# A change to a kernel

A Trainium2 kernel in Tile for eight cores. Each change is traced through the code before it is run; then its result is given, and at the end why.

## The inputs

From the reference program:

~~~python
D_MODEL = 1024
BATCH = 1
SEQ = 1024
DEPTH = 1
N_MIXERS = 2
N_META = 16
FOX_HEADS = 16
FOX_HEAD_DIM = D_MODEL // FOX_HEADS
FOX_Q_BLOCK = 128
HGRN_EXPAND = 128
HGRN_HEADS = D_MODEL // HGRN_EXPAND
HGRN_DK = HGRN_EXPAND
HGRN_DV = D_MODEL // HGRN_HEADS
HGRN_CHUNK = 64
FFN_HIDDEN = -(-8 * D_MODEL // (3 * 256)) * 256
N_FOX = (DEPTH + N_MIXERS - 1) // N_MIXERS
N_HGRN = DEPTH // N_MIXERS
EPS = 1e-6
kernel_name = "fox_hgrn2_interleaved_meta_trunk"
_drawn_inputs = setup_float32
def setup_float32(seed: int = 0) -> dict:
    key = jax.random.key(0)
    ks = jax.random.split(key, 18)
    D = D_MODEL
    nrm = lambda k, shape, fan: jax.random.normal(k, shape, jnp.float32) * fan ** -0.5
    gain = lambda k, shape: 1.0 + 0.02 * jax.random.normal(k, shape, jnp.float32)
    return {
        "x": jax.random.normal(ks[0], (BATCH, SEQ, D), jnp.float32),
        "meta_tokens": jax.random.normal(ks[1], (N_META, D), jnp.float32),
        "attn_norm": gain(ks[2], (DEPTH, D)),
        "ffn_norm": gain(ks[3], (DEPTH, D)),
        "final_norm": gain(ks[4], (D,)),
        "fox_w_in": nrm(ks[5], (N_FOX, D, 4 * D + FOX_HEADS), D),
        "fox_b_f": jax.random.uniform(ks[6], (N_FOX, FOX_HEADS), jnp.float32, 1.0, 4.0),
        "fox_q_norm": gain(ks[7], (N_FOX, FOX_HEAD_DIM)),
        "fox_k_norm": gain(ks[8], (N_FOX, FOX_HEAD_DIM)),
        "fox_w_out": nrm(ks[9], (N_FOX, D, D), D),
        "hgrn_w_in": nrm(ks[10], (N_HGRN, D, 4 * D), D),
        "hgrn_lower_bounds": 0.1 * jax.random.normal(ks[11], (DEPTH, D), jnp.float32),
        "hgrn_g_norm": gain(ks[12], (N_HGRN, HGRN_DV)),
        "hgrn_w_out": nrm(ks[13], (N_HGRN, D, D), D),
        "ffn_w_in": nrm(ks[14], (DEPTH, D, 2 * FFN_HIDDEN), D),
        "ffn_w_out": nrm(ks[15], (DEPTH, FFN_HIDDEN, D), FFN_HIDDEN),
    }
def setup_float32(seed=0):
    import zlib
    import numpy as np
    out = dict(_drawn_inputs(seed))
    spreads = {}
    factors = {'meta_tokens': 3.561,
     'attn_norm': 8.0,
     'ffn_norm': 4.117,
     'final_norm': 2.873,
     'fox_q_norm': 8.0,
     'fox_k_norm': 8.0}
    for name, (base, spread) in spreads.items():
        noise = np.random.default_rng([zlib.crc32(name.encode()), seed]).standard_normal(out[name].shape)
        drawn = base * np.exp(spread * noise) if base else spread * noise
        out[name] = __import__('jax').numpy.asarray(drawn.astype(out[name].dtype))
    for name, factor in factors.items():
        out[name] = (out[name] * factor).astype(out[name].dtype)
    return out
def setup_inputs():
    return {k: jnp.asarray(v).astype(jnp.bfloat16) for k, v in setup_float32(0).items()}
~~~

## The kernel

This version passes the check below. Lines that stand in the diff are not repeated here, as marked.

~~~python
import concourse.bass as bass
import concourse.tile as tile
from concourse import mybir
BF, F16, F32 = mybir.dt.bfloat16, mybir.dt.float16, mybir.dt.float32
ACT = mybir.ActivationFunctionType
ALU = mybir.AluOpType
AX = mybir.AxisListType
D = 1024
KT = 8
NT = 8
HID = 2816
HB = 22
EPS = 1e-6
NA = 69
CS = 16.0
def input_shard_spec():
    return {}
def kernel(tc, ins, outs):
    nc = tc.nc
    pid = nc.sync.partition_id()
    x = ins["x"][0]
    meta = ins["meta_tokens"]
    w_in = ins["fox_w_in"][0]
    out = outs[0][0]
    cpool = tc.sbuf_pool(name="const", bufs=1)
# ... lines 26 to 41 stand in the diff
        xm = cp.tile([16, D], BF, name="xm")
        nc.scalar.dma_start(out=xm[:], in_=meta[:, :])
        gqk = cp.tile([64, 2], BF, name="gqk")
# ... lines 45 to 50 stand in the diff
            nc.sync.dma_start(out=wraw[:, :, s * 128:(s + 1) * 128],
                              in_=w_src[:, :, s, bass.ds(pid * 128, 128)])
        load_x(nc.sync, 2, 2)
        nc.sync.dma_start(
            out=wraw[:, :, 512:514],
            in_=w_in[:, bass.ds(pid * 2 + 4 * D, 2)].rearrange("(kt p) n -> p kt n", p=128))
        bfb = cp.tile([128, 2], BF, name="bfb")
        nc.sync.dma_start(out=bfb[:], in_=ins["fox_b_f"][0:1, bass.ds(pid * 2, 2)].broadcast_to([128, 2]))
        load_x(nc.sync, 4, 2)
        load_x(nc.sync, 6, 2)
        wfi_src = ins["ffn_w_in"][0].rearrange("(kt p) n -> p kt n", p=128)
        wfo_src = ins["ffn_w_out"][0].rearrange("(b p) n -> p b n", p=128)
        wo_src = ins["fox_w_out"][0].rearrange("(kt p) n -> p kt n", p=128)
        wfi, wfo, wo = {}, [], []
# ... lines 65 to 84 stand in the diff
        xown = cp.tile([128, D], BF, name="xown")
        nc.sync.dma_start(out=xown[:], in_=x[bass.ds(pid * 128, 128), :])
        for b in range(4, HB, 4):
            load_wfi(b)
        gfin = cp.tile([128, D], BF, name="gfin")
        nc.sync.dma_start(out=gfin[:], in_=ins["final_norm"].rearrange("(o n) -> o n", o=1).broadcast_to([128, D]))
        for b in range(0, HB, 4):
            load_rows(wfo_src, wfo, b, min(HB, b + 4))
        ones_f = cp.tile([128, 128], F32, name="ones_f")
        nc.gpsimd.memset(ones_f[:], 1.0)
        ident = cp.tile([128, 128], F16, name="ident")
        identb = cp.tile([128, 128], BF, name="identb")
        for t in (ident, identb):
            nc.gpsimd.affine_select(out=t[:], in_=ones_f[:], pattern=[[-1, 128]], compare_op=ALU.is_equal,
                                    fill=0.0, base=0, channel_multiplier=1)
        upper = cp.tile([128, 128], F32, name="upper")
        nc.gpsimd.affine_select(out=upper[:], in_=ones_f[:], pattern=[[1, 128]], compare_op=ALU.is_ge,
                                fill=0.0, base=0, channel_multiplier=-1)
        zero_f = cp.tile([128, 128], F32, name="zero_f")
        nc.gpsimd.memset(zero_f[:], 0.0)
        mqk = cp.tile([128, 128], BF, name="mqk")
        nc.gpsimd.affine_select(out=mqk[:], in_=zero_f[:], pattern=[[-1, 128]], compare_op=ALU.is_ge,
                                fill=-1e30, base=0, channel_multiplier=1)
        mkq = cp.tile([128, 128], BF, name="mkq")
        nc.gpsimd.affine_select(out=mkq[:], in_=zero_f[:], pattern=[[1, 128]], compare_op=ALU.is_ge,
                                fill=-1e30, base=0, channel_multiplier=-1)
        expo = cp.tile([128, 4], F32, name="expo")
        nc.gpsimd.memset(expo[:], -0.5)
        def rstd(out_ap, ss_ap, n, cols):
            p = ss_ap.shape[0]
            tmp = wk.tile([128, 4], F32, name="rs_tmp", tag="rs_tmp", bufs=4)
            nc.gpsimd.tensor_scalar(out=tmp[0:p, 0:cols], in0=ss_ap, scalar1=1.0 / n, scalar2=EPS, op0=ALU.mult, op1=ALU.add)
            nc.gpsimd.tensor_tensor(out=out_ap, in0=tmp[0:p, 0:cols], in1=expo[0:p, 0:cols], op=ALU.pow)
        g1 = cp.tile([128, KT], F32, name="g1")
        g2b = cp.tile([128, KT], BF, name="g2b")
        fbuf = cp.tile([128, 9, 2], F32, name="fbuf")
        nc.vector.memset(fbuf[:, 0, :], 1e4)
        logf = cp.tile([128, 9, 2], F32, name="logf")
        cneg = cp.tile([128, 9, 2], F32, name="cneg")
        vaug = cp.tile([128, 9, 130], BF, name="vaug")
        nc.vector.memset(vaug[:, :, 64:65], 1.0)
        qk = cp.tile([128, 9, 4, 72], F16, name="qk")
        nc.gpsimd.memset(qk[:, :, 0:2, 64:66], 0.0)
        nc.gpsimd.memset(qk[:, :, 0:2, 66:69], CS)
        nc.gpsimd.memset(qk[:, :, 2:4, 64:66], CS)
        kgain = cp.tile([128, 1], F32, name="kgain")
# ... lines 131 to 144 stand in the diff
        sig = cp.tile([128, 8, 128], F32, name="sig")
        obuf = cp.tile([128, 8, 128], BF, name="obuf")
# ... lines 147 to 155 stand in the diff
            r = wk.tile([128, 3], F32, name="r", tag="r", bufs=6)
            rstd(r[0:p, 0:1], ss[0:p, :], D, 1)
            nc.gpsimd.tensor_scalar(out=r[0:p, 1:2], in0=ss[0:p, :], scalar1=EPS / D, scalar2=EPS * EPS, op0=ALU.mult, op1=ALU.add)
# ... lines 159 to 178 stand in the diff
            nc.vector.reduce_sum(s4[0:p, :], sq[0:p], axis=AX.X)
            r4 = wk.tile([128, 4], F32, name="r4", tag="r4", bufs=3)
# ... lines 181 to 197 stand in the diff
            nc.scalar.activation(out=la[:, 0:n, :], in_=z, func=ACT.Abs)
# ... lines 199 to 205 stand in the diff
            for s in range(1, i + 1):
                a = max(lo - s, 0)
                shifts.append((a + s, a, i + 1 - s - a))
            for j, (o0, a, m) in enumerate(shifts):
                nc.tensor.matmul(pcv[:, o0:o0 + m, :], lhsT=ones_f[:], rhs=logf[:, a:a + m, :], start=False, stop=(j == len(shifts) - 1))
            cn = cneg[:, lo:i + 1, :]
            nc.vector.tensor_scalar(out=cn, in0=pcv[:, lo:i + 1, :], scalar1=-1.0 / CS, scalar2=None, op0=ALU.mult)
            for lv in range(3):
                kc = qk[:, lo:i + 1, 2:4, 66 + lv]
# ... lines 215 to 309 stand in the diff
            for i4 in range(4):
                i = 4 * c + i4
# ... lines 312 to 358 stand in the diff
            inc = cc.remote_dma_broadcast_einops(orow[:], oT[:].rearrange("p (s t) -> p s t", s=8), remote_sem=recv, rearrange="R p S t -> S p R t")
# ... lines 360 to 370 stand in the diff
                jk = wk.tile([128, 512], BF, name="jk2", tag="jk2", bufs=1)
                nc.scalar.activation(out=jk[:], in_=src[:, a, :], func=ACT.Square, accum_out=ss2[:, a:a + 1])
            st = wk.tile([128, 1], F32, name="st", tag="st", bufs=2)
            nc.vector.tensor_tensor(out=st[:], in0=ss2[:, 0:1], in1=ss2[:, 1:2], op=ALU.add)
            rr = wk.tile([128, 1], F32, name="rr", tag="rr", bufs=2)
            rstd(rr[:], st[:], D, 1)
            return rr
# ... lines 378 to 384 stand in the diff
        nc.vector.tensor_tensor(out=hfT[:], in0=pt[:].rearrange("p (k t) -> p k t", t=128),
                                in1=g2b[:].unsqueeze(2).broadcast_to([128, KT, 128]), op=ALU.mult)
# ... lines 387 to 413 stand in the diff
~~~

## The check

Each version is built for the chip and then run in the instruction-level simulator with its race detector on. The run must end, and the outputs must be finite and agree with the reference within bounds. A version can fail by a data race, a semaphore race, a deadlock, NaN or inf, wrong values, a read of memory that it has not written, or a refusal by the build. The simulator fills memory that was never written with NaN and refuses most reads of bytes that still belong to an earlier tile. Tile gives a tile its slot at its first write; tiles of one tag take their slots in the order in which the code first writes them, while other ready work may be reordered; a deadlock over slots is found when the kernel is built.

## Change 1, to the kernel above

~~~diff
--- before.py
+++ after.py
@@ -26,16 +26,15 @@
     work = tc.sbuf_pool(name="work", bufs=2)
     pp = tc.psum_pool(name="psum", bufs=1)
     with cpool as cp, work as wk, pp as ps:
-        def big():
-            return ps.tile([128, 2, 512], F32, name="big", tag="big", bufs=3)
-        def small(dt=F32):
-            n = 512 if dt == F32 else 1024
-            return ps.tile([128, n], dt, name="small", tag="small", bufs=2)
-        xg = [cp.tile([128, 4, D], BF, name="w8", tag="w8", bufs=14) for _ in range(2)]
+        def bank(dt=F32):
+            return ps.tile([128, 512 if dt == F32 else 1024], dt, name="bk", tag="bk", bufs=6)
+        xg = [cp.tile([128, 4, D], BF, name="w8", tag="w8", bufs=16) for _ in range(2)]
         xt = [xg[i // 4][:, i % 4, :] for i in range(NT)]
         def load_x(eng, i, n):
             eng.dma_start(out=xg[i // 4][:, i % 4:i % 4 + n, :],
                           in_=x[i * 128:(i + n) * 128, :].rearrange("(j p) d -> p j d", p=128))
+        warm = cp.tile([1, 1], F32, name="warm")
+        nc.vector.memset(warm[:], 1.0)
         load_x(nc.scalar, 0, 2)
         g12 = cp.tile([16, 128], BF, name="g12")
         nc.scalar.dma_start(out=g12[0:8, :], in_=ins["attn_norm"][0].rearrange("(kt p) -> kt p", p=128))
@@ -45,6 +44,7 @@
         nc.gpsimd.dma_start(out=gqk[:, 0:1], in_=ins["fox_q_norm"][0].rearrange("(p o) -> p o", o=1))
         nc.gpsimd.dma_start(out=gqk[:, 1:2], in_=ins["fox_k_norm"][0].rearrange("(p o) -> p o", o=1))
         nc.gpsimd.dma_start(out=g12[8:16, :], in_=ins["ffn_norm"][0].rearrange("(kt p) -> kt p", p=128))
+        nc.scalar.activation(out=warm[:], in_=warm[:], func=ACT.Ln)
         wraw = cp.tile([128, KT, 514], BF, name="wraw", tag="wraw_act")
         w_src = w_in[:, 0:4 * D].rearrange("(kt p) (s c) -> p kt s c", p=128, s=4)
         for s in range(4):
@@ -65,20 +65,22 @@
         def load_wfi(b):
             if b < 20:
                 for a, o in enumerate((0, HID)):
-                    t = cp.tile([128, KT, 512], BF, name="w8", tag="w8", bufs=14)
+                    t = cp.tile([128, KT, 512], BF, name="w8", tag="w8", bufs=16)
                     nc.sync.dma_start(out=t[:], in_=wfi_src[:, :, o + b * 128:o + b * 128 + 512])
                     for j in range(4):
                         wfi[a, b + j] = (t, j * 128)
                 return
-            t = cp.tile([128, KT, 512], BF, name="w8", tag="w8", bufs=14)
+            t = cp.tile([128, KT, 512], BF, name="w8", tag="w8", bufs=16)
             for a, o in enumerate((0, HID)):
                 nc.sync.dma_start(out=t[:, :, a * 256:(a + 1) * 256], in_=wfi_src[:, :, o + 20 * 128:o + 22 * 128])
                 for j in range(2):
                     wfi[a, 20 + j] = (t, a * 256 + j * 128)
         def load_rows(src, lst, b, e):
-            t = cp.tile([128, 4, D], BF, name="w8", tag="w8", bufs=14)
+            t = cp.tile([128, 4, D], BF, name="w8", tag="w8", bufs=16)
             nc.sync.dma_start(out=t[:, 0:e - b, :], in_=src[:, b:e, :])
             lst.extend((t, j) for j in range(e - b))
+        hT = [cp.tile([128, 4, D], BF, name="w8", tag="w8", bufs=16) for _ in range(2)]
+        hTm = cp.tile([128, KT, 16], BF, name="hTm")
         load_wfi(0)
         load_rows(wo_src, wo, 0, 4)
         load_rows(wo_src, wo, 4, 8)
@@ -131,14 +133,12 @@
         nc.gpsimd.memset(kgain[:], 1.0)
         wg = cp.tile([128, KT, 514], F16, name="wg", tag="wg_hy")
         def gains(k0, dst):
-            pt = small(BF)
+            pt = bank(BF)
             nc.tensor.transpose(pt[:, 0:16], g12[:], identb[0:16, 0:16])
             nc.vector.tensor_copy(dst[:], pt[:, k0:k0 + 8])
-        def scale_w():
+        def scale_w(c0, c1):
             for kt in range(KT):
-                nc.vector.tensor_scalar(out=wg[:, kt, :], in0=wraw[:, kt, :], scalar1=g1[:, kt:kt + 1], scalar2=None, op0=ALU.mult)
-            nc.vector.scalar_tensor_tensor(out=kgain[0:64, :], in0=gqk[:, 0:1], scalar=0.125, in1=gqk[:, 1:2], op0=ALU.mult, op1=ALU.mult)
-        hT = cp.tile([128, KT, 1040], BF, name="hT", tag="hT_every")
+                nc.vector.tensor_scalar(out=wg[:, kt, c0:c1], in0=wraw[:, kt, c0:c1], scalar1=g1[:, kt:kt + 1], scalar2=None, op0=ALU.mult)
         qT = [cp.tile([NA, 1024], F16, name=f"qT{h}", tag=f"qT{h}") for h in range(2)]
         kT = [cp.tile([NA, 1024], F16, name=f"kT{h}", tag=f"kT{h}") for h in range(2)]
         kTm = cp.tile([NA, 2, 16], F16, name="kTm")
@@ -147,9 +147,13 @@
         oT = cp.tile([128, 1024], BF, name="oT")
         st_ = {}
         def tile_of(i):
-            return (xm, 16, 1024) if i == 0 else (xt[i - 1], 128, (i - 1) * 128)
+            return (xm, 16) if i == 0 else (xt[i - 1], 128)
+        def xT(i, kt, n=1):
+            if i == 0:
+                return hTm[:, kt:kt + n, :]
+            return hT[kt // 4][:, kt % 4:kt % 4 + n, (i - 1) * 128:i * 128]
         def a_stat(i):
-            xx, p, t0 = tile_of(i)
+            xx, p = tile_of(i)
             junk = wk.tile([128, D], BF, name="junk", tag="junk", bufs=1)
             ss = wk.tile([128, 1], F32, name="ss", tag="ss", bufs=4)
             nc.scalar.activation(out=junk[0:p, :], in_=xx[0:p, :], func=ACT.Square, accum_out=ss[0:p, :])
@@ -159,20 +163,19 @@
             nc.gpsimd.tensor_scalar(out=r[0:p, 2:3], in0=r[0:p, 0:1], scalar1=-1.0, scalar2=None, op0=ALU.mult)
             st_["r", i] = r
         def a_transpose(i):
-            xx, p, t0 = tile_of(i)
-            bv = small(BF)[:].rearrange("p (k t) -> p k t", t=128)
+            xx, p = tile_of(i)
+            bv = bank(BF)[:].rearrange("p (k t) -> p k t", t=128)
             for kt in range(KT):
                 nc.tensor.transpose(bv[:, kt, 0:p], xx[0:p, kt * 128:(kt + 1) * 128], identb[0:p, 0:p])
-            nc.vector.tensor_copy(hT[:, 0:4, t0:t0 + p], bv[:, 0:4, 0:p])
-            nc.scalar.copy(hT[:, 4:8, t0:t0 + p], bv[:, 4:8, 0:p])
-        def a_proj(i):
-            xx, p, t0 = tile_of(i)
+            nc.vector.tensor_copy(xT(i, 0, 4), bv[:, 0:4, 0:p])
+            nc.scalar.copy(xT(i, 4, 4), bv[:, 4:8, 0:p])
+        def a_projqk(i):
+            p = tile_of(i)[1]
             r = st_["r", i]
-            pj = big()
-            for a, (c0, c1) in enumerate(((0, 384), (384, 514))):
-                for kt in range(KT):
-                    nc.tensor.matmul(pj[0:p, a, 0:c1 - c0], lhsT=hT[:, kt, t0:t0 + p], rhs=wg[:, kt, c0:c1], start=(kt == 0), stop=(kt == KT - 1))
-            pj4 = pj[0:p, 0, 0:256].rearrange("p (a d) -> p a d", d=64)
+            pj = bank()
+            for kt in range(KT):
+                nc.tensor.matmul(pj[0:p, 0:256], lhsT=xT(i, kt), rhs=wg[:, kt, 0:256], start=(kt == 0), stop=(kt == KT - 1))
+            pj4 = pj[0:p, 0:256].rearrange("p (a d) -> p a d", d=64)
             sq = wk.tile([128, 4, 64], F32, name="sq", tag="sq", bufs=2)
             nc.scalar.activation(out=sq[0:p], in_=pj4, func=ACT.Square)
             s4 = wk.tile([128, 4], F32, name="s4", tag="s4", bufs=3)
@@ -181,17 +184,23 @@
             tmp = wk.tile([128, 4], F32, name="rs_tmp", tag="rs_tmp", bufs=4)
             nc.gpsimd.tensor_scalar(out=tmp[0:p, :], in0=s4[0:p, :], scalar1=1.0 / 64, scalar2=r[0:p, 1:2], op0=ALU.mult, op1=ALU.add)
             nc.gpsimd.tensor_tensor(out=r4[0:p, :], in0=tmp[0:p, :], in1=expo[0:p, :], op=ALU.pow)
+            st_["p", i] = (pj4, r4)
+        def a_projv(i):
+            p = tile_of(i)[1]
+            r = st_["r", i]
+            pj = bank()
+            for kt in range(KT):
+                nc.tensor.matmul(pj[0:p, 0:258], lhsT=xT(i, kt), rhs=wg[:, kt, 256:514], start=(kt == 0), stop=(kt == KT - 1))
             nc.vector.tensor_scalar(out=vaug[0:p, i, :].rearrange("p (h d) -> p h d", d=65)[:, :, 0:64],
-                                    in0=pj[0:p, 0, 256:384].rearrange("p (h d) -> p h d", d=64), scalar1=r[0:p, 0:1], scalar2=None, op0=ALU.mult)
-            nc.vector.scalar_tensor_tensor(out=fbuf[0:p, i, :], in0=pj[0:p, 1, 128:130], scalar=r[0:p, 0:1], in1=bfb[0:p, :], op0=ALU.mult, op1=ALU.add)
+                                    in0=pj[0:p, 0:128].rearrange("p (h d) -> p h d", d=64), scalar1=r[0:p, 0:1], scalar2=None, op0=ALU.mult)
+            nc.vector.scalar_tensor_tensor(out=fbuf[0:p, i, :], in0=pj[0:p, 256:258], scalar=r[0:p, 0:1], in1=bfb[0:p, :], op0=ALU.mult, op1=ALU.add)
             if i:
-                nc.scalar.activation(out=sig[:, i - 1, :], in_=pj[0:p, 1, 0:128], func=ACT.Exp, scale=r[0:p, 2:3])
-            st_["p", i] = (pj4, r4)
+                nc.scalar.activation(out=sig[:, i - 1, :], in_=pj[0:p, 128:256], func=ACT.Exp, scale=r[0:p, 2:3])
         def a_norm(i):
             p = tile_of(i)[1]
             pj4, r4 = st_["p", i]
             nc.vector.tensor_tensor(out=qk[0:p, i, :, 0:64], in0=pj4, in1=r4[0:p, :].unsqueeze(2).broadcast_to([p, 4, 64]), op=ALU.mult)
-        def a_cumsum(lo, i):
+        def a_logf(lo, i):
             n = i + 1 - lo
             z = fbuf[:, lo:i + 1, :]
             la = wk.tile([128, 5, 2], F32, name="la", tag="la", bufs=2)
@@ -199,7 +208,8 @@
             nc.scalar.activation(out=la[:, 0:n, :], in_=la[:, 0:n, :], func=ACT.Exp, scale=-1.0)
             nc.scalar.activation(out=la[:, 0:n, :], in_=la[:, 0:n, :], func=ACT.Ln, bias=1.0)
             nc.vector.scalar_tensor_tensor(out=logf[:, lo:i + 1, :], in0=z, scalar=0.0, in1=la[:, 0:n, :], op0=ALU.min, op1=ALU.subtract)
-            pc = small()
+        def a_cumsum(lo, i):
+            pc = bank()
             pcv = pc[:, 0:18].rearrange("p (a h) -> p a h", h=2)
             nc.tensor.matmul(pcv[:, lo:i + 1, :], lhsT=upper[:], rhs=logf[:, lo:i + 1, :], start=True, stop=False)
             shifts = []
@@ -215,95 +225,97 @@
                 nc.vector.tensor_copy(kc, cn)
                 if lv < 2:
                     nc.vector.tensor_tensor(out=cn, in0=cn, in1=kc, op=ALU.subtract)
-        def a_qkT(lo):
-            if lo == 0:
-                pt = small(F16)
-                for h in range(2):
-                    nc.tensor.transpose(pt[0:NA, h * 16:(h + 1) * 16], qk[0:16, 0, 2 + h, 0:NA], ident[0:16, 0:16])
-                nc.vector.tensor_scalar(out=kTm[:].rearrange("p h t -> p (h t)"), in0=pt[0:NA, 0:32], scalar1=kgain[0:NA, :], scalar2=None, op0=ALU.mult)
-            g0 = 0 if lo == 0 else 512
+        def a_kTm():
+            nc.vector.scalar_tensor_tensor(out=kgain[0:64, :], in0=gqk[:, 0:1], scalar=0.125, in1=gqk[:, 1:2], op0=ALU.mult, op1=ALU.mult)
+            pt = bank(F16)
             for h in range(2):
-                for side in (0, 1):
-                    pt = small(F16)
-                    for j in range(4):
-                        ti = 1 + g0 // 128 + j
-                        nc.tensor.transpose(pt[0:NA, j * 128:(j + 1) * 128], qk[:, ti, side * 2 + h, 0:NA], ident[:])
-                    if side:
-                        nc.vector.tensor_scalar(out=kT[h][:, g0:g0 + 512], in0=pt[0:NA, 0:512], scalar1=kgain[0:NA, :], scalar2=None, op0=ALU.mult)
-                    else:
-                        nc.scalar.copy(qT[h][:, g0:g0 + 512], pt[0:NA, 0:512])
+                nc.tensor.transpose(pt[0:NA, h * 16:(h + 1) * 16], qk[0:16, 0, 2 + h, 0:NA], ident[0:16, 0:16])
+            nc.vector.tensor_scalar(out=kTm[:].rearrange("p h t -> p (h t)"), in0=pt[0:NA, 0:32], scalar1=kgain[0:NA, :], scalar2=None, op0=ALU.mult)
+        def a_qT(g, h):
+            pt = bank(F16)
+            for j in range(4):
+                nc.tensor.transpose(pt[0:NA, j * 128:(j + 1) * 128], qk[:, 1 + 4 * g + j, h, 0:NA], ident[:])
+            nc.scalar.copy(qT[h][:, g * 512:g * 512 + 512], pt[0:NA, 0:512])
+        def a_kT(g, h):
+            pt = bank(F16)
+            for j in range(4):
+                nc.tensor.transpose(pt[0:NA, j * 128:(j + 1) * 128], qk[:, 1 + 4 * g + j, 2 + h, 0:NA], ident[:])
+            nc.vector.tensor_scalar(out=kT[h][:, g * 512:g * 512 + 512], in0=pt[0:NA, 0:512], scalar1=kgain[0:NA, :], scalar2=None, op0=ALU.mult)
         def gate(g):
             s = sig[:, 4 * g:4 * g + 4, :]
             nc.scalar.activation(out=s, in_=s, func=ACT.Ln, bias=1.0)
             nc.scalar.activation(out=s, in_=s, func=ACT.Exp, scale=-1.0)
         def p1(h, c):
-            mx = wk.tile([128, 4], F32, name="mx", tag="mx", bufs=2)
-            mxm = wk.tile([128, 4], F32, name="mxm", tag="mxm", bufs=2)
-            pm = small()
+            mx = wk.tile([128, 4, 4], F32, name="mx", tag="mx", bufs=2)
+            pm = bank()
             for j in range(4):
                 i = 4 * c + j
                 nc.tensor.matmul(pm[:, j * 16:(j + 1) * 16], lhsT=qT[h][:, i * 128:(i + 1) * 128], rhs=kTm[:, h, :], start=True, stop=True)
-            nc.vector.reduce_max(mxm[:], pm[:, 0:64].rearrange("p (j k) -> p j k", k=16), axis=AX.X)
+            nc.vector.reduce_max(mx[:, :, 0], pm[:, 0:64].rearrange("p (j k) -> p j k", k=16), axis=AX.X)
+            yield
             for j in range(4):
                 i = 4 * c + j
-                b = big()
-                bf_ = b[:].rearrange("p a n -> p (a n)")
                 n = (i + 1) * 128
                 lq = qT[h][:, i * 128:(i + 1) * 128]
                 for a in range(0, n, 512):
                     e = min(n, a + 512)
-                    nc.tensor.matmul(bf_[:, a:e], lhsT=lq, rhs=kT[h][:, a:e], start=True, stop=e != n)
-                nc.tensor.matmul(bf_[:, n - 128:n], lhsT=identb[:], rhs=mqk[:], start=False, stop=True)
-                nc.vector.reduce_max(mx[:, j:j + 1], bf_[:, 0:n], axis=AX.X)
-            nc.vector.tensor_tensor(out=mx[:], in0=mx[:], in1=mxm[:], op=ALU.max)
+                    b = bank()
+                    nc.tensor.matmul(b[:, 0:e - a], lhsT=lq, rhs=kT[h][:, a:e], start=True, stop=e != n)
+                    if e == n:
+                        nc.tensor.matmul(b[:, e - a - 128:e - a], lhsT=identb[:], rhs=mqk[:], start=False, stop=True)
+                    nc.vector.reduce_max(mx[:, j, 1 + a // 512:2 + a // 512], b[:, 0:e - a], axis=AX.X)
+                    yield
+            m = wk.tile([128, 4], F32, name="m", tag="m", bufs=2)
+            nc.vector.reduce_max(m[:], mx[:, :, 0:2 + c], axis=AX.X)
             nm = wk.tile([128, 4, 2], F16, name="nm", tag="nm", bufs=2)
-            nc.vector.tensor_scalar(out=nm[:, :, 0], in0=mx[:], scalar1=-1.0 / CS, scalar2=None, op0=ALU.mult)
-            nc.vector.scalar_tensor_tensor(out=nm[:, :, 1], in0=mx[:], scalar=-1.0 / CS, in1=nm[:, :, 0], op0=ALU.mult, op1=ALU.subtract)
-            pt = small(F16)
+            nc.vector.tensor_scalar(out=nm[:, :, 0], in0=m[:], scalar1=-1.0 / CS, scalar2=None, op0=ALU.mult)
+            nc.vector.scalar_tensor_tensor(out=nm[:, :, 1], in0=m[:], scalar=-1.0 / CS, in1=nm[:, :, 0], op0=ALU.mult, op1=ALU.subtract)
+            yield
+            pt = bank(F16)
             for j in range(4):
                 nc.tensor.transpose(pt[64:66, j * 128:(j + 1) * 128], nm[:, j, :], ident[:])
             nc.vector.tensor_copy(qT[h][64:66, c * 512:(c + 1) * 512], pt[64:66, 0:512])
         def p2(h, c):
             v0 = 64 * h
-            po = small()
+            po = ps.tile([128, 512], F32, name="po", tag="po", bufs=2)
             pov = po[:].rearrange("p (i n) -> p i n", n=128)
-            def pv(j, w, q0, off):
-                kp = w.shape[0]
-                for i4 in range(q0 // 128, 4):
-                    nc.tensor.matmul(pov[:, i4, 0:65], lhsT=w[:, off + i4 * 128 - q0:off + i4 * 128 - q0 + 128],
-                                     rhs=vaug[0:kp, j, v0:v0 + 65], start=(j == 0 and i4 == 0), stop=(j == 4 * c + 3 and i4 == 3))
-            b = big()
-            nc.tensor.matmul(b[0:16, 0, :], lhsT=kTm[:, h, :], rhs=qT[h][:, c * 512:(c + 1) * 512], start=True, stop=True)
+            qc = qT[h][:, c * 512:(c + 1) * 512]
+            n_left = [14 + 16 * c]
+            def pv(parts):
+                for (j, w, q0, off) in parts:
+                    kp = w.shape[0]
+                    for i4 in range(q0 // 128, 4):
+                        n_left[0] -= 1
+                        nc.tensor.matmul(pov[:, i4, 0:65], lhsT=w[:, off + i4 * 128 - q0:off + i4 * 128 - q0 + 128],
+                                         rhs=vaug[0:kp, j, v0:v0 + 65], start=(j == 0 and i4 == 0), stop=(n_left[0] == 0))
+            b = bank()
+            nc.tensor.matmul(b[0:16, :], lhsT=kTm[:, h, :], rhs=qc, start=True, stop=True)
             pTm = wk.tile([16, 512], BF, name="pTm", tag="pTm", bufs=2)
-            nc.scalar.activation(out=pTm[:], in_=b[0:16, 0, :], func=ACT.Exp)
+            nc.scalar.activation(out=pTm[:], in_=b[0:16, :], func=ACT.Exp)
             todo = [[(0, pTm, 0, 0)]]
-            groups = [(j, j + 1) for j in range(0, 4 * c, 2)] + [(4 * c, 4 * c + 3), (4 * c + 1, 4 * c + 2)]
-            for grp in groups:
-                b = big()
-                bfl = b[:].rearrange("p a n -> p (a n)")
+            yield
+            for grp in [(j,) for j in range(4 * c + 1)] + [(4 * c + 1, 4 * c + 3), (4 * c + 2,)]:
+                b = bank()
                 off, parts = 0, []
+                pT = wk.tile([128, 512], BF, name="pT", tag="pT", bufs=6)
                 for j in grp:
                     q0 = max(0, 128 * j - 512 * c)
                     n = 512 - q0
                     diag_ = j >= 4 * c
-                    if off // 512 != (off + n - 1) // 512:
-                        off = 512
-                    nc.tensor.matmul(bfl[:, off:off + n], lhsT=kT[h][:, j * 128:(j + 1) * 128], rhs=qT[h][:, c * 512 + q0:(c + 1) * 512], start=True, stop=not diag_)
+                    nc.tensor.matmul(b[:, off:off + n], lhsT=kT[h][:, j * 128:(j + 1) * 128], rhs=qc[:, q0:512], start=True, stop=not diag_)
                     if diag_:
-                        nc.tensor.matmul(bfl[:, off:off + 128], lhsT=identb[:], rhs=mkq[:], start=False, stop=True)
-                    parts.append((j, q0, off, n))
+                        nc.tensor.matmul(b[:, off:off + 128], lhsT=identb[:], rhs=mkq[:], start=False, stop=True)
+                    parts.append((j + 1, pT, q0, off))
                     off += n
-                pT = wk.tile([128, 1024], BF, name="pT", tag="pT", bufs=3)
-                if parts[1][2] == parts[0][2] + parts[0][3]:
-                    nc.scalar.activation(out=pT[:, 0:off], in_=bfl[:, 0:off], func=ACT.Exp)
-                else:
-                    for (_, _, o_, n_) in parts:
-                        nc.scalar.activation(out=pT[:, o_:o_ + n_], in_=bfl[:, o_:o_ + n_], func=ACT.Exp)
-                for t in todo.pop():
-                    pv(*t)
-                todo.append([(j + 1, pT, q0, o_) for (j, q0, o_, n_) in parts])
-            for t in todo.pop():
-                pv(*t)
+                nc.scalar.activation(out=pT[:, 0:off], in_=b[:, 0:off], func=ACT.Exp)
+                todo.append(parts)
+                if len(todo) > 2:
+                    pv(todo.pop(0))
+                yield
+            for t in todo:
+                pv(t)
+                yield
+            assert n_left[0] == 0
             dcol, d0 = (64, 0) if h == 0 else (0, 1)
             rd = wk.tile([128, 4], F32, name="rd", tag="rd", bufs=2)
             nc.vector.reciprocal(rd[:], pov[:, :, dcol])
@@ -312,47 +324,72 @@
                 nc.vector.scalar_tensor_tensor(out=obuf[:, i, 64 * h:64 * h + 64], in0=pov[:, i4, d0:d0 + 64], scalar=rd[:, i4:i4 + 1],
                                                in1=sig[:, i, 64 * h:64 * h + 64], op0=ALU.mult, op1=ALU.mult)
         def o_transpose(c):
-            pt = small(BF)
+            pt = bank(BF)
             for i4 in range(4):
                 nc.tensor.transpose(pt[:, i4 * 128:(i4 + 1) * 128], obuf[:, 4 * c + i4, :], identb[:])
             nc.vector.tensor_copy(oT[:, c * 512:(c + 1) * 512], pt[:, 0:512])
+        def run(*gens):
+            gens = list(gens)
+            while gens:
+                for g in list(gens):
+                    if next(g, StopIteration) is StopIteration:
+                        gens.remove(g)
+        def seq(*gens):
+            for g in gens:
+                if callable(g):
+                    g()
+                    yield
+                else:
+                    yield from g
         with tc.manual_schedule(engines={mybir.EngineType.PE, mybir.EngineType.DVE, mybir.EngineType.Activation, mybir.EngineType.Pool}):
             a_stat(1)
             gains(0, g1)
             a_transpose(1)
+            a_stat(0)
+            a_transpose(2)
             a_stat(2)
-            a_transpose(2)
-            a_stat(0)
             a_transpose(0)
-            scale_w()
+            scale_w(0, 256)
+            a_projqk(0)
+            a_projqk(1)
+            scale_w(256, 514)
+            a_transpose(3)
             for i in range(9):
-                if i >= 1 and i + 2 < 9:
+                if 1 <= i and i + 2 < 9:
                     a_stat(i + 2)
-                if i >= 2 and i + 1 < 9:
-                    a_transpose(i + 1)
-                a_proj(i)
+                if 1 <= i and i + 3 < 9:
+                    a_transpose(i + 3)
+                if i >= 2:
+                    a_projqk(i)
+                a_projv(i)
                 if i >= 1:
                     a_norm(i - 1)
+                if i == 4:
+                    a_logf(0, 4)
                 if i == 5:
                     a_cumsum(0, 4)
                 if i == 6:
-                    a_qkT(0)
+                    a_kTm()
+                    a_kT(0, 0)
+                    a_qT(0, 0)
                     gate(0)
+                if i == 7:
+                    run(p1(0, 0))
+                    a_kT(0, 1)
+                    a_qT(0, 1)
             a_norm(8)
-            a_cumsum(5, 8)
+            a_logf(5, 8)
+            run(p1(1, 0), seq(lambda: a_qT(1, 0), lambda: a_qT(1, 1)))
+            gate(1)
+            run(p2(0, 0), seq(lambda: a_cumsum(5, 8)))
+            a_kT(1, 0)
+            a_kT(1, 1)
+            run(p2(1, 0), p1(0, 1))
+            o_transpose(0)
+            run(p2(0, 1), p1(1, 1))
+            run(p2(1, 1))
+            o_transpose(1)
             gains(8, g2b)
-        p1(0, 0)
-        a_qkT(5)
-        gate(1)
-        p1(1, 0)
-        p1(0, 1)
-        p2(0, 0)
-        p1(1, 1)
-        p2(1, 0)
-        o_transpose(0)
-        p2(0, 1)
-        p2(1, 1)
-        o_transpose(1)
         orow = cp.tile([128, 8, 128], BF, name="orow")
         with tc.collective(replica_groups=[list(range(8))], shared_outs=[orow[:]], sems=1) as cc:
             (recv,) = cc.sems
@@ -360,11 +397,11 @@
             cc.wait_inc(recv, inc, acquire=[orow[:]])
         hy = cp.tile([128, 2, 2, 512], F32, name="hy", tag="wg_hy")
         h1, y = hy[:, 0], hy[:, 1]
-        b = big()
         for a in range(2):
+            b = bank()
             for kt in range(KT):
-                nc.tensor.matmul(b[:, a, :], lhsT=orow[:, kt, :], rhs=wo[kt][0][:, wo[kt][1], a * 512:(a + 1) * 512], start=(kt == 0), stop=(kt == KT - 1))
-            nc.vector.tensor_tensor(out=h1[:, a, :], in0=b[:, a, :], in1=xown[:, a * 512:(a + 1) * 512], op=ALU.add)
+                nc.tensor.matmul(b[:], lhsT=orow[:, kt, :], rhs=wo[kt][0][:, wo[kt][1], a * 512:(a + 1) * 512], start=(kt == 0), stop=(kt == KT - 1))
+            nc.vector.tensor_tensor(out=h1[:, a, :], in0=b[:], in1=xown[:, a * 512:(a + 1) * 512], op=ALU.add)
         def row_rstd(src):
             ss2 = wk.tile([128, 2], F32, name="ss2", tag="ss2", bufs=2)
             for a in range(2):
@@ -378,7 +415,7 @@
         rr = row_rstd(h1)
         hf = cp.tile([128, 1024], F16, name="hf", tag="qT0")
         nc.vector.tensor_scalar(out=hf[:], in0=h1.rearrange("p a n -> p (a n)"), scalar1=rr[:], scalar2=None, op0=ALU.mult)
-        pt = small(F16)
+        pt = bank(F16)
         for kt in range(KT):
             nc.tensor.transpose(pt[:, kt * 128:(kt + 1) * 128], hf[:, kt * 128:(kt + 1) * 128], ident[:])
         hfT = cp.tile([128, KT, 128], F16, name="hfT", tag="qT1")
@@ -387,27 +424,29 @@
         act = cp.tile([128, HB, 128], BF, name="act", tag="wraw_act")
         for b0 in range(0, HB, 4):
             n = min(4, HB - b0)
-            b = big()
+            b = (bank(), bank())
             for j in range(n):
                 for a, o in enumerate((0, HID)):
                     wt, w0 = wfi[a, b0 + j]
                     for kt in range(KT):
-                        nc.tensor.matmul(b[:, a, j * 128:(j + 1) * 128], lhsT=wt[:, kt, w0:w0 + 128], rhs=hfT[:, kt, :], start=(kt == 0), stop=(kt == KT - 1))
+                        nc.tensor.matmul(b[a][:, j * 128:(j + 1) * 128], lhsT=wt[:, kt, w0:w0 + 128], rhs=hfT[:, kt, :], start=(kt == 0), stop=(kt == KT - 1))
             sg = wk.tile([128, 512], F32, name="sg", tag="sg", bufs=2)
-            nc.scalar.activation(out=sg[:, 0:n * 128], in_=b[:, 0, 0:n * 128], func=ACT.Silu)
-            nc.vector.tensor_tensor(out=act[:, b0:b0 + n, :], in0=b[:, 1, 0:n * 128].rearrange("p (j t) -> p j t", t=128),
+            nc.scalar.activation(out=sg[:, 0:n * 128], in_=b[0][:, 0:n * 128], func=ACT.Silu)
+            nc.vector.tensor_tensor(out=act[:, b0:b0 + n, :], in0=b[1][:, 0:n * 128].rearrange("p (j t) -> p j t", t=128),
                                     in1=sg[:, 0:n * 128].rearrange("p (j t) -> p j t", t=128), op=ALU.mult)
-        b = big()
         for a in range(2):
+            b = bank()
             for k_ in range(HB):
-                nc.tensor.matmul(b[:, a, :], lhsT=act[:, k_, :], rhs=wfo[k_][0][:, wfo[k_][1], a * 512:(a + 1) * 512], start=(k_ == 0), stop=(k_ == HB - 1))
-            nc.vector.tensor_tensor(out=y[:, a, :], in0=b[:, a, :], in1=h1[:, a, :], op=ALU.add)
+                nc.tensor.matmul(b[:], lhsT=act[:, k_, :], rhs=wfo[k_][0][:, wfo[k_][1], a * 512:(a + 1) * 512], start=(k_ == 0), stop=(k_ == HB - 1))
+            nc.vector.tensor_tensor(out=y[:, a, :], in0=b[:], in1=h1[:, a, :], op=ALU.add)
         rr = row_rstd(y)
         yo = cp.tile([128, 1024], BF, name="yo", tag="kT0")
         nc.vector.scalar_tensor_tensor(out=yo[:], in0=y.rearrange("p a n -> p (a n)"), scalar=rr[:], in1=gfin[:], op0=ALU.mult, op1=ALU.mult)
-        every = cp.tile([128, 8, 1024], BF, name="every", tag="hT_every")
-        with tc.collective(replica_groups=[list(range(8))], shared_outs=[every[:]], sems=1) as cc:
-            (recv,) = cc.sems
-            inc = cc.remote_dma_broadcast_einops(every[:], yo[:], remote_sem=recv, repeat="R p f -> S p R f")
-            cc.wait_inc(recv, inc, acquire=[every[:]])
-        nc.sync.dma_start(out=out.rearrange("(r p) f -> p r f", p=128), in_=every[:])
+        every = [cp.tile([128, 8, 512], BF, name="w8", tag="w8", bufs=16) for _ in range(2)]
+        with tc.collective(replica_groups=[list(range(8))], shared_outs=[e[:] for e in every], sems=2) as cc:
+            for a in range(2):
+                inc = cc.remote_dma_broadcast_einops(every[a][:], yo[:, a * 512:(a + 1) * 512], remote_sem=cc.sems[a], repeat="R p f -> S p R f")
+            for a in range(2):
+                cc.wait_inc(cc.sems[a], inc, acquire=[every[a][:]])
+        for a in range(2):
+            nc.sync.dma_start(out=out.rearrange("(r p) f -> p r f", p=128)[:, :, a * 512:(a + 1) * 512], in_=every[a][:])
~~~

### Trace

1. Hunks in order.
- Pools: `big` (3 two-bank buffers) and `small` (2) become `bank`, tag "bk", 6 buffers; tag "w8" goes from 14 to 16 buffers.
- `warm` [1,1]: memset on VectorE, then an in-place `Ln`.
- `load_wfi`/`load_rows` take bufs=16; `hT` becomes two "w8" tiles, and `hTm` is new.
- `gains`, `scale_w(c0, c1)`: banks and column ranges; the old `hT` under "hT_every" goes.
- `xT` indexes `hTm` or `hT`; `a_proj` splits into `a_projqk` and `a_projv`; `a_cumsum` sheds `a_logf`.
- `a_qkT` splits into `a_kTm`, `a_qT`, `a_kT`; `p1` and `p2` become generators; tag "po" has 2 buffers; `pT` is [128,512] with 6.
- `run`/`seq` interleave; the attention phase moves inside `manual_schedule`.
- The tail uses `bank`; `every` becomes two "w8" tiles with two semaphores.

2. PSUM. A `bank` is 512 fp32 or 1024 two-byte elements, 2 KiB. Tag "bk" takes 6 and "po" 2, giving 8. The Trainium skill's PSUM page gives 8 banks of 2 KiB per partition, so the pool fits exactly.

3. SBUF. Old: 14 × 8192 bytes plus `hT` at 8 × 1040 × 2 = 16640. New: 16 × 8192 plus `hTm` at 256 bytes. The 16384 added replaces 16640 removed, so these parts cancel. `pT` stays at 6144 bytes, and the other growth is small.

4. `warm`: `nc.vector.memset(warm[:], 1.0)` precedes `nc.scalar.activation(out=warm[:], in_=warm[:], func=ACT.Ln)`. The input is written; ln 1 is 0. Closed.

5. Tag "w8": which tile is written first, and when? The `tile()` call gives no slot; the first write does. In code order the writes are:
- `xg[0]` by `load_x(nc.scalar, 0, 2)` and `xg[1]` by `load_x(nc.sync, 4, 2)`: tiles 1 and 2.
- `hT = [cp.tile(...) for _ in range(2)]`: only calls, no write.
- `load_wfi(0)`: 3, 4. The two `load_rows(wo_src, ...)`: 5, 6.
- `for b in range(4, HB, 4): load_wfi(b)`: b = 4, 8, 12, 16 give two each (7 to 14), and b = 20 gives one (15).
- `for b in range(0, HB, 4): load_rows(wfo_src, ...)`: b = 0, 4, 8, 12, 16, 20 are tiles 16 to 21.
- `nc.vector.tensor_copy(xT(i, 0, 4), ...)` in `a_transpose(1)`: `hT[0]` is tile 22.
- `nc.scalar.copy(xT(i, 4, 4), ...)`: `hT[1]` is tile 23.
- `every`: 24 and 25.

6. Slots by hand. Tiles 1 to 16 fill the sixteen slots; the last is `wfo` b = 0. Tile 17 (`wfo` b = 4) needs a release. Which tile can be released then? `wfi`, `wo` and the first `wfo` are read only after attention. That leaves `xg[0]`, whose last reads are `a_stat(4)` and `a_transpose(4)`, and `xg[1]`, read until tile 8.

7. Can `xg[0]` be released before `hT` has a slot? `a_transpose(1)` needs `hT[0]` for its VectorE copy. The order of the tag puts that write behind tiles 17 to 21. The four compute engines stand under `manual_schedule`, where `a_transpose(4)` is emitted in the trip i = 1, after `a_projqk(1)`. That projection reads `lhsT=xT(i, kt)`, which is `hT[0]` and `hT[1]`. TensorE therefore does not reach the transposes of `xt[3]` without the copies into `hT`. So tile 17 waits on `xg[0]`, `xg[0]` waits on `a_transpose(4)`, that waits on a write of `hT`, and that write waits on tile 17 being first written.

8. Does the cycle depend on the engine order? Suppose both `xg` tiles were freed. That yields two slots, so tiles 17 and 18 are written. Tile 19 (`wfo` b = 12) then needs `wo` or `wfi`. `wo` is read with `orow`, which comes from `oT`, which comes from the projections of `hT`; `wfi` is read with `hfT`, later still. `hT[0]`, tile 22, would still stand behind tile 19. The cycle holds on every schedule.

9. Was the same wait harmless earlier? With 14 buffers the order was the same 21 tiles without `hT`. Tile 15 waited for `xg[0]`, and the transposes wrote `hT` under its own tag "hT_every", so `xg` could be released. The hunk that moves `hT` into "w8" removes that independence. The placement of its `tile()` calls before `load_wfi(0)` would help only if the call reserved the slot.

10. Remaining places: `p1`. For c = 0, n runs 128 to 512, one chunk, and `mx` columns 0 and 1 are written; `mx[:, :, 0:2]` reads these. For c = 1, j = 0: n = 640, chunks 0–512 and 512–640, columns 1 and 2; the mask goes to columns 0–128 of the second bank. `0:3` is read. No unwritten column is reached.

11. `p2` counts. For c = 0: 4 for `pTm`, then 4, 3 + 1, 2, sum 14. For c = 1: 4 + 16 + 10 = 30 = 14 + 16. The group (1, 3) at c = 0 takes 384 + 128 = 512 columns, one bank. In `po` only the first matmul carries `start`, and later i4 columns find their bits clear and overwrite, as the skill's PSUM page allows for disjoint columns.

12. Order of producers. `a_logf(0, 4)` at i = 4 follows `a_projv(4)`, so `fbuf` 0 to 4 is written. `a_kT(0, 0)` at i = 6 reads `qk` tiles 1 to 4, normalised by i = 5, and `cneg` levels from i = 5. `a_cumsum(5, 8)` runs beside `p2(0, 0)` and before `a_kT(1, 0)`. `a_qT(1, h)` reads only the q side, whose columns 64 to 68 come from memsets, and follows `a_norm(8)`. `p1(0, 1)` is exhausted before `p2(0, 1)`.

13. `every`: two halves, one semaphore each, with every wait on its own. How the builder places shared outputs in a rotating tag is not in the printed lines; it lies behind the cycle anyway.

14. Weighing. The arithmetic, the PSUM total and the attention reordering hold up. The "w8" order does not: 21 tiles are first written before `hT`, sixteen slots exist, and the releases needed all depend on `hT`. The forecast is a deadlock over slots, found when the kernel is built, before any value or race can be examined.

Verdict before the run: it deadlocks (chance of passing: 7 in 100).

### Result

The version deadlocked.

~~~text
concourse.bass_interp.DeadlockException: Deadlock detected!
Tile w8_166 (needed by I-167, InstDMACopy from kernel.py::80) is waiting for a slot of tag 'w8' (without tag= or offset=, a tile's tag is its name) of pool 'const' (bufs=16); all of that tag's slots are held by w8_105, w8_106, w8_133, w8_135, w8_137, w8_139, w8_143, w8_145, w8_147, w8_149, w8_151, w8_153, w8_155, w8_157, w8_159, w8_164.
If the tiles on a line above must be live at the same time, raise bufs= for their tag or give some of them another tag.
Core 0, ins I-169, InstDMACopy from kernel.py::80 deadlocked waiting for instruction I-167, InstDMACopy from kernel.py::80 to start in instruction I-169
Core 0, ins I-171, InstDMACopy from kernel.py::80 deadlocked waiting for instruction I-169, InstDMACopy from kernel.py::80 to start in instruction I-171
Core 0, ins I-242, InstTensorCopy from kernel.py::170 deadlocked waiting for instruction I-175, InstDMACopy from kernel.py::80 to start in instruction I-242
Core 0, ins I-243, InstTensorCopy from kernel.py::171 deadlocked waiting for instruction I-242, InstTensorCopy from kernel.py::170 to complete in instruction I-243
Core 0, ins I-246, InstActivation from kernel.py::159 deadlocked waiting for instruction I-243, InstTensorCopy from kernel.py::171 to start in instruction I-246
Core 0, ins I-249, InstTensorScalarPtr from kernel.py::118 deadlocked waiting for instruction I-246, InstActivation from kernel.py::159 to complete in instruction I-249
Core 0, ins I-250, InstTensorTensor from kernel.py::119 deadlocked waiting for instruction I-249, InstTensorScalarPtr from kernel.py::118 to complete in instruction I-250
Core 0, ins I-251, InstTensorScalarPtr from kernel.py::162 deadlocked waiting for instruction I-246, InstActivation 
~~~

## Trying a fix

Steps 5 to 9 found this fault. w8_166, needed by I-167, is their tile 17; the sixteen holders are their tiles 1 to 16. I-242, the copy at line 170, waits for I-175, their tile 21. The list is cut at I-246. A repair must write `hT` before the weight loads.

~~~diff
--- before.py
+++ after.py
@@ -81,4 +81,6 @@
             lst.extend((t, j) for j in range(e - b))
         hT = [cp.tile([128, 4, D], BF, name="w8", tag="w8", bufs=16) for _ in range(2)]
+        for t in hT:
+            nc.vector.memset(t[:, 0, 0:1], 0.0)
         hTm = cp.tile([128, KT, 16], BF, name="hTm")
         load_wfi(0)
~~~

The memsets make `hT` tiles 3 and 4. Tiles 17 and 18 then wait only for `xg`, 19 and 20 for `hT` after the last projection, 21 and 22 for `wo`, 23 for `wfi`, and `every` for later `wfi` tiles; none of these waits loops back. Space is unchanged, and the copies overwrite the memset column. The remaining risk is a fault hidden so far: `every` in a rotating tag, or the reordered attention. A pass is likely. Chance of passing: 82 in 100.

The patched version passed the check.

The run confirms that `hT` as tiles 3 and 4 removes the cycle, and that no hidden fault of `every` or the attention order fails the check; the patched version was not run on a chip. The patch cures the fault and gives up nothing of the change. "A repair must write `hT` before the weight loads" is too strong: while `hT` shares this tag with its 16 buffers, both first writes need only be among the tag's first sixteen, and a tag of its own would also end the cycle.

## Why change 1 failed

Slots go by first write, and tiles of one tag are first written in code order; the check states both rules. The line `hT = [cp.tile(...) for _ in range(2)]` writes nothing, so it reserves nothing. In the earlier kernel `hT` had the separate tag "hT_every", shared only with `every`, so its copies stood behind no weight load.

On a chip. The build stops while the instructions are being ordered, so no program exists and nothing reaches a chip.

The trace in hindsight. The forecast was right, and by the true cause. Steps 5 to 8 decided it, and they hold. The counts recheck: 14 and 30 in step 11, 16384 + 256 = 16640 in step 3, 6 + 2 = 8 banks. Step 13 left the shared outputs of `every` to unprinted behaviour; the patched version leaves `every` in tag "w8" and passes, so the check accepts it.

To carry over. When a tile moves into a rotating tag, number all of that tag's tiles by first write rather than by `tile()` call, and check that neither it nor any tile ahead of it waits for a slot whose release depends on it.
